# A change to a kernel

A Trainium2 kernel in Tile. Each change is traced through the code before it is run; then its result is given, and at the end why.

## The inputs

From the reference program:

~~~python
D_MODEL = 1024
BATCH = 1
SEQ = 2048
DEPTH = 2
CTX_LEN = 256
GRID_W = 64
HG_HEADS = 4
HG_DK = 64
HG_DV = 64
HG_W = HG_HEADS * HG_DV
MLA_HEADS = 4
MLA_NOPE = 128
MLA_ROPE = 64
MLA_DV = 128
MLA_Q_RANK = 256
MLA_KV_RANK = 128
MLA_QK = MLA_NOPE + MLA_ROPE
MLA_W = MLA_HEADS * MLA_DV
MLA_SCALE = MLA_QK ** -0.5
GLA_HEADS = 4
GLA_DK = 32
GLA_DV = 64
GLA_GATE_RANK = 16
GLA_TAU = 16.0
GLA_W = GLA_HEADS * GLA_DV
MIX_W = HG_W + MLA_W + GLA_W
CHUNK = 64
Q_BLOCK = 128
ROPE_BASE = 10000.0
ROPE_FREQS = MLA_ROPE // 4
NORM_EPS = 1e-6
FORGET_MIN = 1e-6
DEEPNORM_ALPHA = (2 * DEPTH) ** 0.25
DEEPNORM_BETA = (8 * DEPTH) ** -0.25
IN_SPLITS = (HG_HEADS * HG_DK, HG_HEADS * HG_DK, HG_HEADS * HG_DK, HG_W, HG_W,
             MLA_Q_RANK, MLA_KV_RANK, MLA_ROPE, MLA_W,
             GLA_HEADS * GLA_DK, GLA_HEADS * GLA_DK, GLA_W, GLA_GATE_RANK, GLA_GATE_RANK, GLA_W)
IN_W = sum(IN_SPLITS)
kernel_name = "hymba_hgrn2_mla_gla_prefix_trunk"
F32 = jnp.float32
def setup_inputs(seed: int = 0) -> dict:
    key = jax.random.key(seed)
    ks = jax.random.split(key, 19)
    def nrm(k, shape, s):
        return jax.random.normal(k, shape, F32) * s
    D = D_MODEL
    return {
        "x": nrm(ks[0], (BATCH, SEQ, D), 1.0),
        "c": nrm(ks[1], (BATCH, D), 1.0),
        "ctx": nrm(ks[2], (BATCH, CTX_LEN, D), 1.0),
        "c_ctx": nrm(ks[3], (D,), 1.0),
        "w_mod": nrm(ks[4], (DEPTH, D, 3 * D), 0.5 * D ** -0.5),
        "b_mod": nrm(ks[5], (DEPTH, 3 * D), 0.02),
        "w_in": nrm(ks[6], (DEPTH, D, IN_W), D ** -0.5),
        "w_out": nrm(ks[7], (DEPTH, MIX_W, D), DEEPNORM_BETA * MIX_W ** -0.5),
        "ln_g": 1.0 + nrm(ks[8], (DEPTH, D), 0.02),
        "ln_b": nrm(ks[9], (DEPTH, D), 0.02),
        "hg_lb_logits": nrm(ks[10], (DEPTH, 2, HG_HEADS * HG_DK), 0.5),
        "hg_norm_g": 1.0 + nrm(ks[11], (DEPTH, HG_DV), 0.02),
        "mla_q_norm_g": 1.0 + nrm(ks[12], (DEPTH, MLA_Q_RANK), 0.02),
        "mla_kv_norm_g": 1.0 + nrm(ks[13], (DEPTH, MLA_KV_RANK), 0.02),
        "mla_w_uq": nrm(ks[14], (DEPTH, MLA_Q_RANK, MLA_HEADS * MLA_QK), MLA_Q_RANK ** -0.5),
        "mla_w_ukv": nrm(ks[15], (DEPTH, MLA_KV_RANK, MLA_HEADS * (MLA_NOPE + MLA_DV)),
                          MLA_KV_RANK ** -0.5),
        "gla_w_a2": nrm(ks[16], (DEPTH, 2, GLA_GATE_RANK, GLA_HEADS * GLA_DK),
                         GLA_GATE_RANK ** -0.5),
        "gla_b_a": nrm(ks[17], (DEPTH, 2, GLA_HEADS * GLA_DK), 0.1),
        "gla_norm_g": 1.0 + nrm(ks[18], (DEPTH, GLA_DV), 0.02),
    }
def setup_inputs(seed=0):
    import zlib
    import numpy as np
    out = dict(_drawn_inputs(seed))
    spreads = {}
    factors = {'ctx': 8.0,
     'c_ctx': 8.0,
     'b_mod': 8.0,
     'hg_lb_logits': 8.0,
     'hg_norm_g': 8.0,
     'mla_q_norm_g': 8.0,
     'mla_kv_norm_g': 8.0,
     'mla_w_uq': 8.0,
     'mla_w_ukv': 3.131,
     'gla_w_a2': 6.224,
     'gla_b_a': 8.0,
     'gla_norm_g': 8.0}
    for name, (base, spread) in spreads.items():
        noise = np.random.default_rng([zlib.crc32(name.encode()), seed]).standard_normal(out[name].shape)
        drawn = base * np.exp(spread * noise) if base else spread * noise
        out[name] = __import__('jax').numpy.asarray(drawn.astype(out[name].dtype))
    for name, factor in factors.items():
        out[name] = (out[name] * factor).astype(out[name].dtype)
    return out
~~~

## The kernel

This version passes the check below. Parts that the changes do not touch are left out, as marked.

~~~python
from contextlib import ExitStack
import concourse.bass as bass
import concourse.tile as tile
from concourse import mybir
from concourse.masks import make_identity
F32 = mybir.dt.float32
F32R = mybir.dt.float32r
U8 = mybir.dt.uint8
AF = mybir.ActivationFunctionType
ALU = mybir.AluOpType
AX = mybir.AxisListType
PSUM = bass.MemoryType.PSUM
DRAM = bass.MemoryType.DRAM
P = 128
D = 1024
KD = D // P
CTX = 256
NCT = CTX // P
DEPTH = 2
TCOLS = 1024
NCOLS = 2016
ALPHA = float((2 * DEPTH) ** 0.25)
SCALE = float(192.0 ** -0.5)
EPS = 1e-6
FMIN = 1e-6
SEG = 128
def view(ap, offset, dims, parts=None):
    pd = list(ap.ap[0])
    if parts is not None:
        pd[1] = parts
    return bass.AP(ap.tensor, ap.offset + offset, [pd] + [list(d) for d in dims])
class Trunk:
    def __init__(self, ctx, tc, io, nlat):
        self.tc = tc
        self.nc = tc.nc
        self.io = io
        self.nlat = nlat
# ... lines 38 to 45 stand in the diff
            nc.scalar.copy(hi, src)
        else:
            nc.vector.tensor_copy(hi, src)
        if lo_eng == "pool":
            nc.gpsimd.tensor_tensor(lo, src, hi, op=ALU.subtract)
        else:
            nc.vector.tensor_tensor(lo, src, hi, op=ALU.subtract)
    def rsqrt(self, pool, v, n, name):
        r = pool.tile([P, n], F32, tag=name, name=name)
        self.nc.gpsimd.tensor_tensor(r, v, self.mhalf[:, :n], op=ALU.pow)
        return r
    def constants(self):
        nc, io, c = self.nc, self.io, self.cpool
        self.ident = c.tile([P, P], F32, name="ident")
        make_identity(nc, self.ident)
# ... lines 61 to 63 left out
        with self.tc.tile_pool(name="cm", bufs=1) as cm:
            mf = cm.tile([P, 6, 64], F32, name="mf")
            nc.sync.dma_start(out=mf, in_=io["lmask"])
            nc.vector.tensor_copy(self.mask, mf)
    def layer_params(self, l):
        nc, io, tc = self.nc, self.io, self.tc
        S = {}
        c = self.cpool
        S["mod"] = self.dpool.tile([2, 3 * D], F32, name=f"mod{l}")
        S["scT"] = c.tile([P, KD, 2], F32, tag="scT", bufs=2, name=f"scT{l}")
        S["shT"] = c.tile([P, KD, 2], F32, tag="shT", bufs=2, name=f"shT{l}")
        with tc.tile_pool(name=f"mp{l}", bufs=1, reuse_waits="tile") as mp, \
                tc.tile_pool(name=f"mps{l}", bufs=1, reuse_waits="tile", space=PSUM) as ps:
            cs = mp.tile([P, KD, 2], F32, name="cs")
            nc.sync.dma_start(out=cs[:, :, 0], in_=io["c"][0].rearrange("(k p) -> p k", p=P))
            nc.sync.dma_start(out=cs[:, :, 1], in_=io["c_ctx"].rearrange("(k p) -> p k", p=P))
            sg = mp.tile([P, KD, 2], F32, name="sg")
            nc.scalar.activation(sg, cs, AF.Sigmoid)
            sc = mp.tile([P, KD, 2], F32, name="sc")
            nc.vector.tensor_mul(sc, sg, cs)
            bm = mp.tile([2, 3 * D], F32, name="bm")
            nc.scalar.dma_start(out=bm, in_=io["b_mod"][l:l + 1, :].to_broadcast([2, 3 * D]))
            row = mp.tile([2, 3 * D], F32, name="row")
            wm = io["w_mod"][l].rearrange("(k p) n -> p k n", p=P)
            for nb in range(6):
                pm = ps.tile([2, 512], F32, tag="pm", bufs=2, name="pm")
                for kk in range(4):
                    w = mp.tile([P, 2, 512], F32, tag="w", bufs=6, name="w")
                    eng = nc.sync if kk % 2 else nc.scalar
# ... lines 93 to 98 left out
            pt = ps.tile([P, 2 * KD, 2], F32, name="pt")
            for j in range(2 * KD):
                nc.tensor.transpose(pt[:, j, :], row[:, j * P:(j + 1) * P], self.ident[0:2, 0:2])
            nc.vector.tensor_copy(S["shT"], pt[:, 0:KD, :])
            nc.vector.tensor_scalar(S["scT"], pt[:, KD:2 * KD, :], 1.0, None, op0=ALU.add)
            nc.sync.dma_start(out=S["mod"], in_=row)
            if l > 0:
# ... lines 106 to 118 left out
                lb = c.tile([P, 4], F32, tag="lb", name=f"lb{l}")
# ... lines 120 to 122 left out
                oml = c.tile([P, 4], F32, tag="oml", name=f"oml{l}")
# ... lines 124 to 128 left out
            nc.scalar.dma_start(out=uk, in_=io["ukT"][l].rearrange("h d r -> d h r"))
            ur = mp.tile([P, 2, 256], F32, name="ur")
            nc.scalar.dma_start(out=ur, in_=io["uqr"][l].rearrange("(b p) n -> p b n", p=P))
            S["mh"] = c.tile([P, 2, 4, P], F32R, tag="mh", name=f"mh{l}")
            S["ml"] = c.tile([P, 2, 4, P], F32R, tag="ml", name=f"ml{l}")
            for b in range(2):
                pw = ps.tile([P, 4, P], F32, tag="pm", bufs=2, name="pw")
# ... lines 136 to 138 left out
                self.split(S["mh"][:, b], S["ml"][:, b], pw)
            S["urh"] = c.tile([P, 2, 256], F32R, tag="urh", name=f"urh{l}")
            S["url"] = c.tile([P, 2, 256], F32R, tag="url", name=f"url{l}")
            self.split(S["urh"], S["url"], ur)
            S["uv"] = c.tile([P, 4, P], F32, tag="uv", name=f"uv{l}")
            nc.sync.dma_start(out=S["uv"], in_=io["uv"][l].rearrange("r (h d) -> r h d", h=4))
            S["wa2"] = c.tile([32, 2, P], F32, tag="wa2", name=f"wa2{l}")
            nc.vector.memset(S["wa2"], 0.0)
            for d in range(2):
                nc.sync.dma_start(out=S["wa2"][16 * d:16 * d + 16, d, :], in_=io["w_a2"][l, d])
            S["ba"] = c.tile([P, 2], F32, tag="ba", name=f"ba{l}")
            nc.sync.dma_start(out=S["ba"], in_=io["ba_cols"][l])
        d = self.dpool
        nt = self.nt
        S["F"] = d.tile([P, 2, 3, nt], F32, name=f"dF{l}")
        S["K"] = d.tile([P, 2, 2, nt], F32, name=f"dK{l}")
        S["GK"] = d.tile([P, nt], F32, name=f"dGK{l}")
        S["Q"] = d.tile([P, 3, nt], F32, name=f"dQ{l}")
        S["nat"] = d.tile([nt, 1536], F32, name=f"dnat{l}")
        S["cqT"] = d.tile([P, 2, nt], F32, name=f"dcq{l}")
        S["kT"] = d.tile([P, 2, nt], F32, name=f"dkT{l}")
        S["kN"] = d.tile([P, self.ntiles, P], F32, name=f"dkN{l}")
        S["sb"] = d.tile([P, self.ntiles, 2, 3, 64], F32, name=f"dsb{l}")
        S["y"] = d.tile([nt, D], F32, name=f"dy{l}")
        return S
    def xrows(self, l, t):
        if l > 0:
            return self.xs[t * P:(t + 1) * P, :]
        if t < NCT:
# ... lines 168 to 381 stand in the diff
            return slice(s * P + 64 * e, s * P + 64 * e + 64), slice(64 * e, 64 * e + 64), s, h
        r = 64 * e + 32 * (s - 2)
        return slice(2 * P + r, 2 * P + r + 32), slice(r, r + 32), 2, h
    def chunk_products(self, rp, rps, kT, vt, name):
        nc = self.nc
        pk = rps.tile([P, 3, P], F32, tag="mi", name="pk")
        for b in range(3):
            nc.tensor.transpose(pk[:, b, :], kT[:, b, :], self.ident)
        kn = rp.tile([P, 3 * P], F32, tag="kn", bufs=2, name="kn")
        nc.scalar.copy(kn, pk.rearrange("p b n -> p (b n)"))
        pu = rps.tile([P, 2, 512], F32, tag="R", name=name)
        for h in (0, 1, 4, 5, 2, 3, 6, 7):
            ksl, rows, blk, vb = self.head_rows(h)
            for c in range(2):
                cs = slice(64 * c, 64 * c + 64)
                nc.tensor.matmul(pu[rows, c, blk * 64:blk * 64 + 64], kn[cs, ksl],
                                 vt[cs, vb * 64:vb * 64 + 64], start=True, stop=True,
                                 tile_position=(64 * c, rows.start))
        return pu
    def back_states(self, S, rp, rps):
        nc = self.nc
        st = rp.tile([P, 3, 64], F32, tag="sf", bufs=4, name="stb")
        nc.vector.memset(st, 0.0)
        for t in list(range(NCT))[::-1] + list(range(NCT, self.ntiles))[::-1]:
            tk = slice(t * P, (t + 1) * P)
            f = rp.tile([P, 1 + 3 * SEG], F32, tag="fa", bufs=2, name="bf")
            nc.gpsimd.memset(f[:, 0:1], 0.0)
            nc.sync.dma_start(out=f[:, 1:].rearrange("p (b n) -> p b n", b=3), in_=S["F"][:, 1, :, tk])
            k = rp.tile([P, 3, SEG], F32, tag="ka", bufs=2, name="bk")
            nc.scalar.dma_start(out=k[:, 0:2, :], in_=S["K"][:, 1, :, tk])
            nc.scalar.dma_start(out=k[:, 2, :], in_=S["GK"][:, tk])
            vt = rp.tile([P, 512], F32, tag="vg", bufs=2, name="bv")
            nc.sync.dma_start(out=vt, in_=S["nat"][tk, 0:512])
            pe = rp.tile([P, 3 * SEG], F32, tag="qa", name="bpe")
            nc.vector.tensor_tensor_scan(pe, f[:, 0:3 * SEG], self.reset, 0.0, op0=ALU.mult, op1=ALU.max)
            tt = rp.tile([P, 3, SEG // 64], F32, tag="btt", bufs=2, name="btt")
            last = [[SEG, 3], [64, SEG // 64]]
            nc.vector.tensor_tensor(tt, view(pe[:], 63, last), view(f[:], 64, last), op=ALU.mult)
            kf = k.rearrange("p b n -> p (b n)")
            nc.vector.tensor_tensor(kf, kf, pe, op=ALU.mult)
            pu = self.chunk_products(rp, rps, k, vt, "pub")
            for c in (1, 0):
                nc.scalar.dma_start(out=S["sb"][:, t, c], in_=st)
                nst = rp.tile([P, 3, 64], F32, tag="sf", bufs=4, name="stb")
                for b in range(3):
                    nc.vector.scalar_tensor_tensor(
                        out=nst[:, b, :], in0=st[:, b, :], scalar=tt[:, b, c:c + 1],
                        in1=pu[:, c, b * 64:b * 64 + 64], op0=ALU.mult, op1=ALU.add)
                st = nst
            yield
    def recur(self, l, S, rp, rps):
        nc = self.nc
        L3 = 3 * SEG
        L4 = 4 * SEG
        st = rp.tile([P, 3, 64], F32, tag="sf", bufs=4, name="stf")
        nc.vector.memset(st, 0.0)
        for t in range(self.ntiles):
            tk = slice(t * P, (t + 1) * P)
            need = l < DEPTH - 1 or t >= NCT
            fa = rp.tile([P, 2, 3, SEG], F32, tag="fa", bufs=2, name="fa")
            nc.sync.dma_start(out=fa, in_=S["F"][:, :, :, tk])
            ka = rp.tile([P, 2, 3, SEG], F32, tag="ka", bufs=2, name="ka")
            for d in range(2):
                nc.scalar.dma_start(out=ka[:, d, 0:2, :], in_=S["K"][:, d, :, tk])
                nc.scalar.dma_start(out=ka[:, d, 2, :], in_=S["GK"][:, tk])
            vt = rp.tile([P, 1024], F32, tag="vg", bufs=2, name="vg")
            nc.sync.dma_start(out=vt, in_=S["nat"][tk, 0:1024])
            if need:
                qs = self.qs[t % 2]
                nc.sync.dma_start(out=qs[:, 0:2, :], in_=S["Q"][:, 0:2, tk])
                for e in range(2):
                    for i in range(2):
                        r = 64 * e + 32 * i
                        nc.sync.dma_start(out=qs[r:r + 32, 2 + i, :], in_=S["Q"][r:r + 32, 2, tk])
                sbt = rp.tile([P, 2, 3, 64], F32, tag="sbt", bufs=2, name="sbt")
                nc.scalar.dma_start(out=sbt, in_=S["sb"][:, t])
                qa = rp.tile([P, 2, 4, SEG], F32, tag="qa", name="qa")
                for d in range(2):
                    nc.vector.tensor_tensor(qa[:, 1 - d, 0:3, :], qs[:, 0:3, :], fa[:, d], op=ALU.mult)
                    nc.vector.tensor_tensor(qa[:, 1 - d, 3, :], qs[:, 3, :], fa[:, d, 2, :], op=ALU.mult)
                ksum = rp.tile([P, 3, SEG], F32, tag="km", bufs=2, name="ksum")
                nc.vector.tensor_tensor(ksum, ka[:, 0], ka[:, 1], op=ALU.add)
                acc = rp.tile([P, 2, 256], F32, tag="acc", bufs=2, name="acc")
            ta = fa
            for lv in range(-1, 6):
                c = 1 if lv < 0 else 1 << lv
                if need:
                    if lv < 0:
                        km = ksum
                    else:
                        km = rp.tile([P, 3, SEG], F32, tag="km", bufs=2, name="km")
                        nc.scalar.copy(km.rearrange("p b (a d c) -> p (b a) d c", d=2, c=c),
# ... lines 474 to 479 left out
                kap, tap = ka[:], ta[:]
                if lv < 5 and need:
                    kv = view(kap, 0, [[2 * c, nb], [L3 + c, 2], [1, c]])
                    nc.vector.tensor_tensor(kv, kv, view(tap, 1, [[2, nb], [lt - 1, 2], [0, c]]), op=ALU.mult)
                else:
                    kv = view(kap, 0, [[2 * c, nb], [1, c]])
                    nc.vector.tensor_tensor(kv, kv, view(tap, 1, [[2, nb], [0, c]]), op=ALU.mult)
                if need:
                    qap = qa[:]
                    nq = SEG // (2 * c)
                    for d in range(2):
                        q0 = d * (L4 + c)
                        tb = lt + 1 if d == 0 else 0
# ... lines 493 to 499 left out
                ta = tn
            pu = self.chunk_products(rp, rps, ka[:, 0], vt, "puf")
            sts = []
            for c in range(2):
# ... lines 504 to 509 left out
                st = nst
# ... lines 511 to 513 left out
    def level_scores(self, rps, km, q, c, lv, acc):
        nc = self.nc
        pa = rps.tile([P, 2, 512], F32, tag="R", name="pa")
        for sl in range(4):
            for ch in range(2):
                tk = ch * 64
# ... lines 520 to 535 left out
    def chunk_outputs(self, S, rp, rps, t, acc, qa, vt, sbt, sts):
# ... lines 537 to 540 left out
        po = rps.tile([P, 2, 512], F32, tag="R", name="po")
# ... lines 542 to 560 left out
        ss = rp.tile([P, 8], F32, tag="rss", bufs=2, name="rss")
        nc.vector.tensor_reduce(ss, sq.rearrange("p (h d) -> p h d", d=64), axis=AX.X, op=ALU.add)
        nc.vector.tensor_scalar(ss, ss, 1.0 / 64, EPS, op0=ALU.mult, op1=ALU.add)
        r = self.rsqrt(rp, ss, 8, "rrs")
        o3 = o.rearrange("p (h d) -> p h d", d=64)
        nc.vector.tensor_tensor(o3, o3, r.unsqueeze(2).to_broadcast([P, 8, 64]), op=ALU.mult)
        nc.vector.tensor_mul(o, o, vt[:, 512:1024])
        nc.sync.dma_start(out=S["y"][t * P:(t + 1) * P, 0:512], in_=o)
    def query_group(self, S, ap, aps, t):
# ... lines 570 to 572 left out
        nc.sync.dma_start(out=cq, in_=S["cqT"][:, :, t * P:t * P + 256])
        ch = ap.tile([P, 2, 256], F32R, tag="cqh", name="cqh")
        cl = ap.tile([P, 2, 256], F32R, tag="cql", name="cql")
        self.split(ch, cl, cq)
        G["qh"], G["ql"] = [], []
        for hp in range(2):
# ... lines 579 to 587 left out
                        n += 1
            self.split(qh, ql, pq)
            G["qh"].append(qh)
            G["ql"].append(ql)
        G["rh"], G["rl"] = [], []
        for j in range(2):
            pr = aps.tile([P, 256], F32, tag="mi", name="pr")
            tk = slice(j * P, (j + 1) * P)
            n = 0
            for b in range(2):
                for c, w in ((ch, S["urh"]), (ch, S["url"]), (cl, S["urh"])):
                    nc.tensor.matmul(pr, c[:, b, tk], w[:, b, :], start=(n == 0), stop=(n == 5))
                    n += 1
# ... lines 601 to 607 stand in the diff
            pt = aps.tile([P, 4, P], F32, tag="mi", name="ptq")
            for h in range(4):
                nc.tensor.transpose(pt[:, h, :], qn[:, h].rearrange("p i f -> p (i f)"), self.ident)
            rh = ap.tile([P, 4, P], F32R, tag="rh", bufs=3, name="rh")
            rl = ap.tile([P, 4, P], F32R, tag="rl", bufs=3, name="rl")
            self.split(rh, rl, pt)
            G["rh"].append(rh)
            G["rl"].append(rl)
        return G
    def attend(self, S, K, ap, aps, G, t, j):
        nc = self.nc
        nk = CTX if t < NCT else self.nt
        nch = nk // P
        tk = slice(j * P, (j + 1) * P)
        mg = ap.tile([P, 512], F32, tag="mg", bufs=2, name="mg")
        nc.sync.dma_start(out=mg, in_=S["nat"][t * P:(t + 1) * P, 1024:1536])
        ym = ap.tile([P, 512], F32, tag="ym", bufs=2, name="ym")
        for hp in range(2):
            pexp, rinv = [], []
            for i in range(2):
                h = 2 * hp + i
                sx = ap.tile([P, self.nt], F32, tag="sx", bufs=3, name="sx")
                mx = ap.tile([P, 8], F32, tag="mx", bufs=2, name="mx")
                nb = 0
                for s in range(0, nk, 512):
                    n = min(512, nk - s)
                    pss = aps.tile([P, 512], F32, tag="s", bufs=2, name="pss")
                    ks = slice(s, s + n)
                    nc.tensor.matmul(pss[:, :n], G["qh"][hp][:, i, tk], K["cth"][:, ks], start=True, stop=False)
                    nc.tensor.matmul(pss[:, :n], G["qh"][hp][:, i, tk], K["ctl"][:, ks], start=False, stop=False)
                    nc.tensor.matmul(pss[:, :n], G["ql"][hp][:, i, tk], K["cth"][:, ks], start=False, stop=False)
                    nc.tensor.matmul(pss[:, :n], G["rh"][j][:, h, :], K["ks"][:, ks], start=False, stop=False)
                    nc.tensor.matmul(pss[:, :n], G["rl"][j][:, h, :], K["ks"][:, ks], start=False, stop=True)
                    nc.vector.tensor_scalar(sx[:, ks], pss[:, :n], SCALE, None, op0=ALU.mult, op1=ALU.max,
                                            accum_out=mx[:, nb:nb + 1])
                    nb += 1
                nm = ap.tile([P, 1], F32, tag="nm", bufs=2, name="nm")
                if nb > 1:
                    nc.vector.tensor_reduce(nm, mx[:, :nb], axis=AX.X, op=ALU.max)
# ... lines 647 to 656 left out
            def weigh(kc, ph, pl):
                for c in range(2):
                    ks = slice((kc + c) * P, (kc + c + 1) * P)
                    nc.tensor.matmul(oc, K["cnh"][:, ks], ph[:, c, :], start=(kc + c == 0), stop=False)
                    nc.tensor.matmul(oc, K["cnl"][:, ks], ph[:, c, :], start=False, stop=False)
                for c in range(2):
                    ks = slice((kc + c) * P, (kc + c + 1) * P)
                    nc.tensor.matmul(oc, K["cnh"][:, ks], pl[:, c, :], start=False, stop=(kc + c == nch - 1))
            held = None
            for kc in range(0, nch, 2):
                pt = aps.tile([P, 2, 2, P], F32, tag="pt", bufs=2, name="ptp")
# ... lines 668 to 689 left out
    def mix(self, l, S):
        nc, tc = self.nc, self.tc
        with tc.tile_pool(name=f"ap{l}", bufs=1, reuse_waits="tile") as ap, tc.tile_pool(name=f"rp{l}", bufs=1, reuse_waits="tile") as rp, \
                tc.tile_pool(name=f"aps{l}", bufs=1, reuse_waits="tile", space=PSUM) as ps:
# ... lines 694 to 703 left out
                nc.vector.tensor_tensor(K["ks"][64:128, ks], raw[1][64:128, ks], K["ks"][64:128, ks],
                                        op=ALU.subtract)
# ... lines 706 to 742 left out
    def output(self, l, S):
        nc, io, tc = self.nc, self.io, self.tc
        last = l == DEPTH - 1
        with tc.tile_pool(name=f"op{l}", bufs=1, reuse_waits="tile") as op, \
                tc.tile_pool(name=f"ops{l}", bufs=1, reuse_waits="tile", space=PSUM) as ps:
# ... lines 748 to 761 left out
            for t in range(NCT if last else 0, self.ntiles):
                who = 1 if t < NCT else 0
# ... lines 764 to 766 left out
                xt = op.tile([P, D], F32, tag="xt", bufs=2, name="xto")
# ... lines 768 to 770 left out
                for q in range(2):
                    pt = ps.tile([P, 4, P], F32, tag="tr", bufs=3, name="pty")
# ... lines 773 to 777 left out
                for n in range(2):
                    cs = slice(n * 512, (n + 1) * 512)
                    pz = ps.tile([P, 512], F32, tag="pz", bufs=4, name="pzo")
# ... lines 781 to 786 left out
                st = op.tile([P, 2, 6], F32, tag="sto", bufs=2, name="sto")
                for i in range(2):
                    nc.vector.bn_stats(st[:, i, :], z[:, i * 512:(i + 1) * 512])
                mv = op.tile([P, 2], F32, tag="mvo", bufs=2, name="mvo")
                nc.vector.bn_aggr(mv, st)
                ve = op.tile([P, 1], F32, tag="veo", bufs=2, name="veo")
                nc.vector.tensor_scalar(ve, mv[:, 1:2], EPS, None, op0=ALU.add)
                rs = self.rsqrt(op, ve, 1, "rso")
                nc.vector.scalar_tensor_tensor(out=z, in0=z, scalar=mv[:, 0:1], in1=lng,
                                               op0=ALU.subtract, op1=ALU.mult)
                nc.vector.scalar_tensor_tensor(out=z, in0=z, scalar=rs, in1=lnb, op0=ALU.mult, op1=ALU.add)
                if last:
                    nc.sync.dma_start(out=io["out"][0][(t - NCT) * P:(t - NCT + 1) * P, :], in_=z)
                else:
                    nc.sync.dma_start(out=self.xs_next[rows, :], in_=z)
    def run(self):
        tc = self.tc
        self.xs = None
        for l in range(DEPTH):
# ... lines 806 to 808 left out
            if l < DEPTH - 1:
                self.xs_next = self.dpool.tile([self.nt, D], F32, name=f"xs{l}")
            self.output(l, S)
            if l < DEPTH - 1:
                self.xs = self.xs_next
def host_arrays(i):
    import numpy as np
    g = {k: np.asarray(v) for k, v in i.items()}
    depth = g["w_in"].shape[0]
    nlat = g["x"].shape[1]
    cuts = np.cumsum([0, 256, 256, 256, 256, 256, 256, 128, 64, 512, 128, 128, 256, 16, 16, 256])
    names = ["hq", "hff", "hfb", "hi", "hgate", "mcq", "mckv", "mkr", "mgate", "gq", "gk", "gv", "gaf", "gab", "ggate"]
    col = {n: np.arange(cuts[j], cuts[j + 1]) for j, n in enumerate(names)}
    def heads(a, b):
        r = []
        for e in range(2):
            for s in range(4):
                h, src = (2 * s + e, a) if s < 2 else (2 * e + s - 2, b)
                r.append(src[64 * h:64 * h + 64])
        return np.concatenate(r)
# ... lines 829 to 835 stand in the diff
    hg, gl = g["hg_norm_g"], g["gla_norm_g"]
    lb = g["hg_lb_logits"].reshape(depth, 2, 2, 128)
    f = np.float32
    pos_r = np.repeat(np.arange(nlat // 64, dtype=f), 64)
    pos_c = np.tile(np.arange(64, dtype=f), nlat // 64)
    inv = f(1.0) / (f(10000.0) ** (np.arange(16, dtype=f) / f(16)))
    ang = (np.stack([pos_r, pos_c], -1)[:, :, None] * inv).astype(np.float64)
    cs, sn = np.cos(ang).astype(f), np.sin(ang).astype(f)
    j = np.arange(64)
    masks = []
    for lv in range(6):
        c = 1 << lv
        same = (j[:, None] // (2 * c)) == (j[None, :] // (2 * c))
        masks.append(same & ((j[:, None] // c) != (j[None, :] // c)))
    mask = np.stack(masks, 1).astype(np.float32)
    arrays = {
        "x": g["x"], "c": g["c"], "ctx": g["ctx"], "c_ctx": g["c_ctx"], "w_mod": g["w_mod"], "b_mod": g["b_mod"],
        "w_in": g["w_in"][:, :, order], "w_out": g["w_out"][:, yorder, :], "ln_g": g["ln_g"], "ln_b": g["ln_b"],
        "lb_cols": lb.transpose(3, 0, 1, 2).reshape(128, depth, 4),
        "gcat": np.concatenate([hg, hg, gl, gl, hg, hg, gl, gl], 1),
        "gq": g["mla_q_norm_g"], "gkv": g["mla_kv_norm_g"],
# ... lines 857 to 859 left out
        "rope": np.stack([np.stack([cs, cs], 2).reshape(nlat, 64), np.stack([-sn, sn], 2).reshape(nlat, 64)], 1),
# ... lines 861 to 863 left out
def build(nc, arrays, nlat):
    io = {}
    for name, a in arrays.items():
        io[name] = nc.dram_tensor(f"in_{name}_dram", a.shape, mybir.dt.from_np(a.dtype), kind="ExternalInput").ap()
    io["out"] = nc.dram_tensor("out_0_dram", (1, nlat, D), F32, kind="ExternalOutput").ap()
    with tile.TileContext(nc) as tc, ExitStack() as ctx:
        Trunk(ctx, tc, io, nlat).run()
# ... lines 871 to 878 left out
~~~

## The check

Each version is built for the chip and then run in the instruction-level simulator with its race detector on. The run must end, and the outputs must be finite and agree with the reference within bounds. A version can fail by a data race, a semaphore race, a deadlock, NaN or inf, wrong values, a read of memory that it has not written, or a refusal by the build. The simulator fills memory that was never written with NaN and refuses most reads of bytes that still belong to an earlier tile. Tile gives a tile its slot at its first write; tiles of one tag take their slots in the order in which the code first writes them, while other ready work may be reordered; a deadlock over slots is found when the kernel is built. The race detector takes semaphore waits and drains, with what follows from them, as order. Queue order serves between TensorE's matmuls and transposes, except in the row-tile case below; on another engine it does not order a compute instruction's write after an earlier compute instruction's read, whatever the distance. It also counts as data races, when nothing orders them, two engines on one PSUM bank and 32-partition quadrant, reads included; two matmuls from different row tiles of one tiling mode into one bank and quadrant; and two Pool instructions in which different Q7 cores both read or both write the same 16 partitions, the cores being counted from each operand's start partition. A wait on an engine's compute instruction covers its earlier compute instructions. Most reads of SBUF or PSUM bytes last written under another tensor's name are refused, padding included.

## Change 1, to the kernel above

~~~diff
--- before.py
+++ after.py
@@ -38,8 +38,13 @@
         self.nt = CTX + nlat
         self.ntiles = self.nt // P
         self.cpool = ctx.enter_context(tc.tile_pool(name="cpool", bufs=1))
+        self.npool = 0
         self.dpool = ctx.enter_context(tc.tile_pool(name="dpool", bufs=1, space=DRAM))
         self.constants()
+    def pool(self, ctx, psum=False):
+        self.npool += 1
+        kw = dict(space=PSUM) if psum else {}
+        return ctx.enter_context(self.tc.tile_pool(name=f"pool{self.npool}", bufs=1, reuse_waits="tile", **kw))
     def split(self, hi, lo, src, hi_eng="act", lo_eng="dve"):
         nc = self.nc
         if hi_eng == "act":
@@ -168,214 +173,222 @@
             return self.io["ctx"][0][t * P:(t + 1) * P, :]
         return self.io["x"][0][(t - NCT) * P:(t - NCT + 1) * P, :]
     def project(self, l, S):
-        nc, io, tc = self.nc, self.io, self.tc
-        TBT = 6
-        blocks = []
-        t = 0
-        while t < self.ntiles:
-            n = min(TBT, self.ntiles - t)
-            blocks.append((t, n))
-            t += n
-        with tc.tile_pool(name=f"pp{l}", bufs=1, reuse_waits="tile") as pp, \
-                tc.tile_pool(name=f"pps{l}", bufs=1, reuse_waits="tile", space=PSUM) as ps:
+        nc, io = self.nc, self.io
+        with ExitStack() as ctx:
+            R = {nm: self.pool(ctx) for nm in ("h", "ln", "w", "lat", "out")}
+            ps = self.pool(ctx, psum=True)
             for nm, n in (("gcat", 512), ("gq", 256), ("gkv", 128)):
-                S[nm] = pp.tile([P, n], F32, name=nm)
+                S[nm] = R["out"].tile([P, n], F32, name=nm)
                 nc.scalar.dma_start(out=S[nm], in_=io[nm][l:l + 1, :].to_broadcast([P, n]))
-            for t0, n in blocks:
-                self.project_block(l, S, pp, ps, t0, n)
-    def project_block(self, l, S, pp, ps, t0, ntl):
+            npair = self.ntiles // 2
+            for p0 in range(0, npair, 3):
+                self.project_block(l, S, R, ps, list(range(p0, min(p0 + 3, npair))))
+    def normed_pair(self, l, S, R, ps, pr):
+        nc = self.nc
+        ln = R["ln"]
+        who = 1 if 2 * pr < NCT else 0
+        xn = []
+        for j in range(2):
+            xt = ln.tile([P, D], F32, tag="xt", bufs=3, name="xt")
+            nc.sync.dma_start(out=xt, in_=self.xrows(l, 2 * pr + j))
+            st = ln.tile([P, 2, 6], F32, tag="st", bufs=2, name="st")
+            for i in range(2):
+                nc.vector.bn_stats(st[:, i, :], xt[:, i * 512:(i + 1) * 512])
+            mv = ln.tile([P, 2], F32, tag="mv", bufs=2, name="mv")
+            nc.vector.bn_aggr(mv, st)
+            ve = ln.tile([P, 1], F32, tag="ve", bufs=2, name="ve")
+            nc.vector.tensor_scalar(ve, mv[:, 1:2], EPS, None, op0=ALU.add)
+            rs = self.rsqrt(ln, ve, 1, "rs")
+            nc.vector.tensor_scalar(xt, xt, mv[:, 0:1], rs, op0=ALU.subtract, op1=ALU.mult)
+            xn.append(xt)
+        hf = ln.tile([P, KD, 256], F32, tag="hf", name="hf")
+        for kp in range(KD // 2):
+            pt = ps.tile([P, 2, 2, P], F32, tag="tr", bufs=2, name="pt")
+            for i in range(2):
+                k = 2 * kp + i
+                for j in range(2):
+                    nc.tensor.transpose(pt[:, i, j, :], xn[j][:, k * P:(k + 1) * P], self.ident)
+            for i in range(2):
+                k = 2 * kp + i
+                nc.scalar.activation(hf[:, k, :], pt[:, i].rearrange("p j n -> p (j n)"), AF.Identity,
+                                     bias=S["shT"][:, k, who:who + 1], scale=S["scT"][:, k, who:who + 1])
+        hh = R["h"].tile([P, KD, 256], F32R, tag="hh", bufs=4, name="hh")
+        hl = R["h"].tile([P, KD, 256], F32R, tag="hl", bufs=4, name="hl")
+        self.split(hh, hl, hf, hi_eng="dve")
+        return hh, hl
+    def project_block(self, l, S, R, ps, pairs):
         nc, io = self.nc, self.io
-        TB = ntl * P
-        TBM = 6 * P
-        hh = pp.tile([P, KD, TBM], F32R, tag="hh", name="hh")
-        hl = pp.tile([P, KD, TBM], F32R, tag="hl", name="hl")
-        for pr in range(ntl // 2):
-            who = 1 if t0 + 2 * pr < NCT else 0
-            xn = []
-            for j in range(2):
-                t = t0 + 2 * pr + j
-                xt = pp.tile([P, D], F32, tag="xt", bufs=3, name="xt")
-                nc.sync.dma_start(out=xt, in_=self.xrows(l, t))
-                st = pp.tile([P, 2, 6], F32, tag="st", bufs=2, name="st")
-                for i in range(2):
-                    nc.vector.bn_stats(st[:, i, :], xt[:, i * 512:(i + 1) * 512])
-                mv = pp.tile([P, 2], F32, tag="mv", bufs=2, name="mv")
-                nc.vector.bn_aggr(mv, st)
-                ve = pp.tile([P, 1], F32, tag="ve", bufs=2, name="ve")
-                nc.vector.tensor_scalar(ve, mv[:, 1:2], EPS, None, op0=ALU.add)
-                rs = self.rsqrt(pp, ve, 1, "rs")
-                nc.vector.tensor_scalar(xt, xt, mv[:, 0:1], rs, op0=ALU.subtract, op1=ALU.mult)
-                xn.append(xt)
-            hf = pp.tile([P, KD, 256], F32, tag="hf", name="hf")
-            for kp in range(KD // 2):
-                pt = ps.tile([P, 2, 2, P], F32, tag="tr", bufs=2, name="pt")
-                for i in range(2):
-                    k = 2 * kp + i
-                    for j in range(2):
-                        nc.tensor.transpose(pt[:, i, j, :], xn[j][:, k * P:(k + 1) * P], self.ident)
-                for i in range(2):
-                    k = 2 * kp + i
-                    nc.scalar.activation(hf[:, k, :], pt[:, i].rearrange("p j n -> p (j n)"), AF.Identity,
-                                         bias=S["shT"][:, k, who:who + 1],
-                                         scale=S["scT"][:, k, who:who + 1])
-            cols = slice(pr * 256, pr * 256 + 256)
-            self.split(hh[:, :, cols], hl[:, :, cols], hf, hi_eng="dve")
+        h = {pr: self.normed_pair(l, S, R, ps, pr) for pr in pairs}
+        need = [pr for pr in pairs if l < DEPTH - 1 or 2 * pr >= NCT]
         wsrc = io["w_in"][l].rearrange("(k p) n -> p k n", p=P)
         def weights(c0, n):
-            wh = pp.tile([P, KD, 512], F32R, tag="wh", bufs=2, name="wh")
-            wl = pp.tile([P, KD, 512], F32R, tag="wl", bufs=2, name="wl")
-            for kk in range(4):
-                w = pp.tile([P, 2, 512], F32, tag="wraw", bufs=3, name="wraw")
-                eng = nc.sync if kk % 2 else nc.scalar
-                eng.dma_start(out=w[:, :, :n], in_=wsrc[:, 2 * kk:2 * kk + 2, c0:c0 + n])
-                ks = slice(2 * kk, 2 * kk + 2)
+            wh = R["w"].tile([P, KD, 256], F32R, tag="wh", bufs=2, name="wh")
+            wl = R["w"].tile([P, KD, 256], F32R, tag="wl", bufs=2, name="wl")
+            for kk in range(2):
+                w = R["w"].tile([P, 4, 256], F32, tag="wraw", bufs=3, name="wraw")
+                ks = slice(4 * kk, 4 * kk + 4)
+                (nc.sync if kk else nc.scalar).dma_start(out=w[:, :, :n], in_=wsrc[:, ks, c0:c0 + n])
                 self.split(wh[:, ks, :n], wl[:, ks, :n], w[:, :, :n], lo_eng="pool")
             return wh, wl
-        wh, wl = weights(TCOLS + 1536, 480)
-        zaT = pp.tile([32, TBM], F32, tag="zaT", name="zaT")
-        for j in range(ntl):
-            pj = self.nat_matmul(ps, hh, hl, wh, wl, j, 480)
-            self.latents(l, S, pp, ps, pj, t0 + j, zaT[:, j * P:(j + 1) * P])
-        self.gla_decay(S, pp, ps, zaT, t0 * P, TB)
-        subs = [(s, min(384, TB - s)) for s in range(0, TB, 384)]
-        tsl = slice(t0 * P, t0 * P + TB)
-        def stage():
-            return pp.tile([P, TBM], F32, tag="stg", bufs=3, name="stg")
-        def t_matmul(wh, wl, b, s, n):
-            pj = ps.tile([P, 512], F32, tag="pj", bufs=4, name="pj")
-            w = slice(b * P, (b + 1) * P)
-            for k in range(KD):
-                nc.tensor.matmul(pj[:, :n], wh[:, k, w], hh[:, k, s:s + n], start=(k == 0), stop=False)
-                nc.tensor.matmul(pj[:, :n], wh[:, k, w], hl[:, k, s:s + n], start=False, stop=False)
-                nc.tensor.matmul(pj[:, :n], wl[:, k, w], hh[:, k, s:s + n], start=False, stop=(k == KD - 1))
+        def natural(pr, w, n):
+            pj = ps.tile([P, 2, 256], F32, tag="pj", bufs=4, name="pj")
+            for j in range(2):
+                tk = slice(j * P, (j + 1) * P)
+                for k in range(KD):
+                    for a, b in ((0, 0), (0, 1), (1, 0)):
+                        nc.tensor.matmul(pj[:, j, :n], h[pr][a][:, k, tk], w[b][:, k, :n],
+                                         start=(k == 0 and a + b == 0), stop=(k == KD - 1 and a == 1))
             return pj
-        for g in range(2):
-            wh, wl = weights(g * 512, 512)
-            for b in range(4):
-                cb = g * 4 + b
-                sa = stage()
-                sb = stage() if 2 <= cb < 6 else None
-                for s, n in subs:
-                    pj = t_matmul(wh, wl, b, s, n)
-                    o = sa[:, s:s + n]
-                    if cb < 2:
-                        nc.scalar.activation(o, pj[:, :n], AF.Silu)
-                    elif cb < 6:
-                        nc.scalar.activation(o, pj[:, :n], AF.Sigmoid)
-                        nc.scalar.activation(sb[:, s:s + n], pj[:, :n], AF.Sigmoid, scale=-1.0)
-                    elif cb == 6:
-                        nc.scalar.mul(o, pj[:, :n], float(32.0 ** -0.5))
-                    else:
-                        nc.vector.tensor_copy(o, pj[:, :n])
-                if cb < 2:
-                    nc.sync.dma_start(out=S["Q"][:, cb, tsl], in_=sa[:, :TB])
-                elif cb < 6:
-                    d, bl = (cb - 2) // 2, cb % 2
-                    col = 2 * d + bl
+        def transposed(pr, w):
+            pj = ps.tile([P, 2, 256], F32, tag="pj", bufs=4, name="pj")
+            for j in range(2):
+                cs = slice(j * P, (j + 1) * P)
+                for k in range(KD):
+                    for a, b in ((0, 0), (1, 0), (0, 1)):
+                        nc.tensor.matmul(pj[:, j, :], w[b][:, k, cs], h[pr][a][:, k, :],
+                                         start=(k == 0 and a + b == 0), stop=(k == KD - 1 and b == 1))
+            return pj
+        def stage(i=0):
+            return R["out"].tile([P, 2, 256], F32, tag="stg", bufs=4, name="stg")
+        w = weights(TCOLS + 1536, 224)
+        zaT = R["lat"].tile([32, 3, 256], F32, tag="zaT", name="zaT")
+        for i, pr in enumerate(pairs):
+            self.key_latents(S, R["lat"], ps, natural(pr, w, 224), pr, zaT[:, i, :])
+        self.gla_decay(S, R["lat"], ps, zaT, pairs)
+        w = weights(TCOLS + 1760, 256)
+        for pr in need:
+            self.query_latents(S, R["lat"], ps, natural(pr, w, 256), pr)
+        for g in range(4):
+            w = weights(g * 256, 256)
+            for pr in (need if g == 0 else pairs):
+                tk = slice(pr * 256, pr * 256 + 256)
+                pj = transposed(pr, w)
+                o = stage()
+                if g == 0:
+                    nc.scalar.activation(o, pj, AF.Silu)
+                    nc.sync.dma_start(out=S["Q"][:, 0:2, tk], in_=o)
+                elif g < 3:
+                    d = g - 1
+                    o2 = stage()
+                    nc.scalar.activation(o, pj, AF.Sigmoid)
+                    nc.scalar.activation(o2, pj, AF.Sigmoid, scale=-1.0)
                     if "lb" in S:
-                        nc.vector.tensor_scalar(sa[:, :TB], sa[:, :TB], S["oml"][:, col:col + 1],
-                                                S["lb"][:, col:col + 1], op0=ALU.mult, op1=ALU.add)
-                        nc.vector.tensor_scalar(sb[:, :TB], sb[:, :TB], S["oml"][:, col:col + 1], None,
-                                                op0=ALU.mult)
-                    nc.vector.tensor_scalar(sa[:, :TB], sa[:, :TB], FMIN, None, op0=ALU.max)
-                    nc.sync.dma_start(out=S["F"][:, d, bl, tsl], in_=sa[:, :TB])
-                    nc.scalar.dma_start(out=S["K"][:, d, bl, tsl], in_=sb[:, :TB])
-                elif cb == 6:
-                    nc.sync.dma_start(out=S["Q"][:, 2, tsl], in_=sa[:, :TB])
+                        for b in range(2):
+                            col = 2 * d + b
+                            nc.vector.tensor_scalar(o[:, b], o[:, b], S["oml"][:, col:col + 1],
+                                                    S["lb"][:, col:col + 1], op0=ALU.mult, op1=ALU.add)
+                            nc.vector.tensor_scalar(o2[:, b], o2[:, b], S["oml"][:, col:col + 1], None, op0=ALU.mult)
+                    nc.vector.tensor_scalar(o, o, FMIN, None, op0=ALU.max)
+                    nc.sync.dma_start(out=S["F"][:, d, 0:2, tk], in_=o)
+                    nc.scalar.dma_start(out=S["K"][:, d, 0:2, tk], in_=o2)
                 else:
-                    nc.sync.dma_start(out=S["GK"][:, tsl], in_=sa[:, :TB])
-        for g in range(3):
-            wh, wl = weights(TCOLS + g * 512, 512)
-            for j in range(ntl):
-                t = t0 + j
-                pj = self.nat_matmul(ps, hh, hl, wh, wl, j, 512)
-                o = pp.tile([P, 512], F32, tag="sn", bufs=3, name="sn")
-                if g == 0:
+                    nc.scalar.mul(o[:, 0], pj[:, 0], float(32.0 ** -0.5))
+                    nc.scalar.copy(o[:, 1], pj[:, 1])
+                    nc.sync.dma_start(out=S["Q"][:, 2, tk], in_=o[:, 0])
+                    nc.scalar.dma_start(out=S["GK"][:, tk], in_=o[:, 1])
+        for g in range(6):
+            w = weights(TCOLS + g * 256, 256)
+            for pr in (pairs if g < 2 else need):
+                pj = natural(pr, w, 256)
+                o = stage()
+                if g < 2:
                     nc.vector.tensor_copy(o, pj)
                 else:
                     nc.scalar.activation(o, pj, AF.Silu)
-                    if g == 1:
-                        nc.vector.tensor_mul(o, o, S["gcat"])
-                nc.sync.dma_start(out=S["nat"][t * P:(t + 1) * P, g * 512:(g + 1) * 512], in_=o)
-    def nat_matmul(self, ps, hh, hl, wh, wl, j, n):
-        nc = self.nc
-        pj = ps.tile([P, 512], F32, tag="pj", bufs=4, name="pj")
-        tk = slice(j * P, (j + 1) * P)
-        for k in range(KD):
-            nc.tensor.matmul(pj[:, :n], hh[:, k, tk], wh[:, k, :n], start=(k == 0), stop=False)
-            nc.tensor.matmul(pj[:, :n], hh[:, k, tk], wl[:, k, :n], start=False, stop=False)
-            nc.tensor.matmul(pj[:, :n], hl[:, k, tk], wh[:, k, :n], start=False, stop=(k == KD - 1))
-        return pj
-    def rope(self, pool, out, src, t, nh):
-        nc = self.nc
-        tbl = pool.tile([P, 2, 64], F32, tag="ropt", bufs=2, name="ropt")
-        nc.scalar.dma_start(out=tbl, in_=self.io["rope"][(t - NCT) * P:(t - NCT + 1) * P, :, :])
-        ct, sn = tbl[:, 0, :], tbl[:, 1, :]
+                    if g < 4:
+                        gc = S["gcat"][:, (g - 2) * 256:(g - 1) * 256]
+                        nc.vector.tensor_tensor(o, o, gc.unsqueeze(1).to_broadcast([P, 2, 256]), op=ALU.mult)
+                dst = S["nat"][pr * 256:pr * 256 + 256, g * 256:(g + 1) * 256]
+                nc.sync.dma_start(out=dst.rearrange("(j p) n -> p j n", p=P), in_=o)
+    def rope(self, pool, out, src, t, per_tile):
+        nc = self.nc
+        n = src.shape[1]
+        nt = n if per_tile else 1
+        tbl = pool.tile([P, 2, 2, 64], F32, tag="ropt", bufs=2, name="ropt")
+        r0 = (t - NCT) * P
+        nc.scalar.dma_start(out=tbl[:, :, 0:nt, :],
+                            in_=self.io["rope"][r0:r0 + nt * P].rearrange("(j p) c f -> p c j f", p=P))
+        def table(c):
+            return tbl[:, c, 0:nt, :] if per_tile else tbl[:, c, 0:1, :].to_broadcast([P, n, 64])
         ta = pool.tile([P, 4, 64], F32, tag="ropa", bufs=2, name="ropa")
         tb = pool.tile([P, 4, 64], F32, tag="ropb", bufs=2, name="ropb")
-        nc.vector.tensor_tensor(ta[:, :nh, :], src, ct.unsqueeze(1).to_broadcast([P, nh, 64]), op=ALU.mult)
-        s4 = src.rearrange("p h (a b f) -> p h a b f", a=2, b=2)
-        t4 = tb[:, :nh, :].rearrange("p h (a b f) -> p h a b f", a=2, b=2)
-        n4 = sn.rearrange("p (a b f) -> p a b f", a=2, b=2)
-        for b in range(2):
-            for a in range(2):
-                nc.vector.tensor_tensor(t4[:, :, a, b, :], s4[:, :, a, 1 - b, :],
-                                        n4[:, a, b, :].unsqueeze(1).to_broadcast([P, nh, 16]), op=ALU.mult)
+        nc.vector.tensor_tensor(ta[:, :n, :], src, table(0), op=ALU.mult)
+        sn = table(1)
+        for a in range(2):
+            for b in range(2):
+                d = slice(32 * a + 16 * b, 32 * a + 16 * b + 16)
+                o = slice(32 * a + 16 * (1 - b), 32 * a + 16 * (1 - b) + 16)
+                nc.vector.tensor_tensor(tb[:, :n, d], src[:, :, o], sn[:, :, d], op=ALU.mult)
         for i in range(2):
-            nc.vector.tensor_tensor(out[:, :, i, :], ta[:, :nh, :], tb[:, :nh, :], op=ALU.add)
-    def latents(self, l, S, pp, ps, pj, t, zaT):
-        nc = self.nc
-        jk = pp.tile([P, 256], F32, tag="jk", name="jk")
-        ss = pp.tile([P, 2], F32, tag="ss", bufs=2, name="ss")
-        nc.scalar.activation(jk, pj[:, 0:256], AF.Square, accum_out=ss[:, 0:1])
-        nc.scalar.activation(jk[:, 0:128], pj[:, 256:384], AF.Square, accum_out=ss[:, 1:2])
-        v = pp.tile([P, 2], F32, tag="ssv", bufs=2, name="ssv")
-        nc.vector.tensor_scalar(v[:, 0:1], ss[:, 0:1], 1.0 / 256, EPS, op0=ALU.mult, op1=ALU.add)
-        nc.vector.tensor_scalar(v[:, 1:2], ss[:, 1:2], 1.0 / 128, EPS, op0=ALU.mult, op1=ALU.add)
-        r = self.rsqrt(pp, v, 2, "rs2")
-        nt = pp.tile([P, 512], F32, tag="ltn", bufs=2, name="ltn")
-        nc.vector.scalar_tensor_tensor(out=nt[:, 0:256], in0=pj[:, 0:256], scalar=r[:, 0:1], in1=S["gq"],
-                                       op0=ALU.mult, op1=ALU.mult)
-        nc.vector.scalar_tensor_tensor(out=nt[:, 256:384], in0=pj[:, 256:384], scalar=r[:, 1:2], in1=S["gkv"],
-                                       op0=ALU.mult, op1=ALU.mult)
-        kd = nt[:, 384:512].rearrange("p (h i f) -> p h i f", h=1, i=2)
-        kr = pj[:, 384:448].rearrange("p (h f) -> p h f", h=1)
+            nc.vector.tensor_tensor(out[:, :, i, :], ta[:, :n, :], tb[:, :n, :], op=ALU.add)
+    def rms(self, pool, pj, n, tag):
+        nc = self.nc
+        jk = pool.tile([P, 256], F32, tag="jk", name="jk")
+        ss = pool.tile([P, 2], F32, tag="ss", bufs=2, name="ss")
+        for j in range(2):
+            nc.scalar.activation(jk[:, :n], pj[:, j, 0:n], AF.Square, accum_out=ss[:, j:j + 1])
+        nc.vector.tensor_scalar(ss, ss, 1.0 / n, EPS, op0=ALU.mult, op1=ALU.add)
+        return self.rsqrt(pool, ss, 2, tag)
+    def key_latents(self, S, pp, ps, pj, pr, zaT):
+        nc = self.nc
+        t = 2 * pr
+        r = self.rms(pp, pj, 128, "rsk")
+        cn = pp.tile([P, 2, P], F32, tag="ltn", bufs=2, name="ltn")
+        for j in range(2):
+            nc.vector.scalar_tensor_tensor(out=cn[:, j, :], in0=pj[:, j, 0:128], scalar=r[:, j:j + 1], in1=S["gkv"],
+                                           op0=ALU.mult, op1=ALU.mult)
+        kd = pp.tile([P, 2, 2, 64], F32, tag="lkd", bufs=2, name="lkd")
         if t >= NCT:
-            self.rope(pp, kd, kr, t, 1)
+            self.rope(pp, kd, pj[:, :, 128:192], t, True)
         else:
             for i in range(2):
-                nc.vector.tensor_copy(kd[:, :, i, :], kr)
-        zn = pp.tile([P, 32], F32, tag="zn", bufs=2, name="zn")
-        nc.vector.tensor_copy(zn, pj[:, 448:480])
+                nc.vector.tensor_copy(kd[:, :, i, :], pj[:, :, 128:192])
+        zn = pp.tile([P, 2, 32], F32, tag="zn", bufs=2, name="zn")
+        nc.vector.tensor_copy(zn, pj[:, :, 192:224])
         pt = ps.tile([P, 4, P], F32, tag="tr", bufs=2, name="ptl")
-        for i in range(4):
-            nc.tensor.transpose(pt[:, i, :], nt[:, i * P:(i + 1) * P], self.ident)
-        pz = ps.tile([32, P], F32, tag="tz", name="pz")
-        nc.tensor.transpose(pz, zn, self.ident)
-        tk = slice(t * P, (t + 1) * P)
+        pz = ps.tile([32, 2, P], F32, tag="tz", name="pz")
+        for j in range(2):
+            nc.tensor.transpose(pt[:, j, :], cn[:, j, :], self.ident)
+            nc.tensor.transpose(pt[:, 2 + j, :], kd[:, j].rearrange("p i f -> p (i f)"), self.ident)
+            nc.tensor.transpose(pz[:, j, :], zn[:, j, :], self.ident)
         tt = pp.tile([P, 4, P], F32, tag="ltt", bufs=2, name="ltt")
         nc.scalar.copy(tt, pt)
-        nc.scalar.dma_start(out=S["cqT"][:, :, tk], in_=tt[:, 0:2, :])
-        nc.sync.dma_start(out=S["kT"][:, :, tk], in_=tt[:, 2:4, :])
-        nc.sync.dma_start(out=S["kN"][:, t, :], in_=nt[:, 256:384])
-        nc.scalar.copy(zaT, pz)
-    def gla_decay(self, S, pp, ps, zaT, tok0, TB):
-        nc = self.nc
+        nc.scalar.copy(zaT, pz.rearrange("p j n -> p (j n)"))
+        tk = slice(pr * 256, pr * 256 + 256)
+        nc.sync.dma_start(out=S["kT"][:, :, tk], in_=tt.rearrange("p (c j) n -> p c (j n)", c=2))
+        nc.scalar.dma_start(out=S["kN"][:, t:t + 2, :], in_=cn)
+    def query_latents(self, S, pp, ps, pj, pr):
+        nc = self.nc
+        r = self.rms(pp, pj, 256, "rsq")
+        cn = pp.tile([P, 2, 256], F32, tag="lqn", name="lqn")
+        for j in range(2):
+            nc.vector.scalar_tensor_tensor(out=cn[:, j, :], in0=pj[:, j, :], scalar=r[:, j:j + 1], in1=S["gq"],
+                                           op0=ALU.mult, op1=ALU.mult)
+        pt = ps.tile([P, 2, 2, P], F32, tag="tr", bufs=2, name="ptl")
+        for b in range(2):
+            for j in range(2):
+                nc.tensor.transpose(pt[:, b, j, :], cn[:, j, b * P:(b + 1) * P], self.ident)
+        tt = pp.tile([P, 2, 256], F32, tag="ltt", bufs=2, name="ltt")
+        nc.scalar.copy(tt, pt.rearrange("p b j n -> p b (j n)"))
+        nc.scalar.dma_start(out=S["cqT"][:, :, pr * 256:pr * 256 + 256], in_=tt)
+    def gla_decay(self, S, pp, ps, zaT, pairs):
+        nc = self.nc
+        n = len(pairs)
         for d in range(2):
-            xs = pp.tile([P, 6 * P], F32, tag="stg", bufs=3, name="gxs")
-            ab = pp.tile([P, 6 * P], F32, tag="stg", bufs=3, name="gab")
-            for s in range(0, TB, 384):
-                n = min(384, TB - s)
-                px = ps.tile([P, 512], F32, tag="pj", bufs=4, name="px")
-                nc.tensor.matmul(px[:, :n], S["wa2"][:, d, :], zaT[:, s:s + n], start=True, stop=True)
-                nc.vector.tensor_scalar(xs[:, s:s + n], px[:, :n], S["ba"][:, d:d + 1], None, op0=ALU.add)
-            x, a = xs[:, :TB], ab[:, :TB]
+            xs = pp.tile([P, 3, 256], F32, tag="gxs", name="gxs")
+            a = pp.tile([P, 3, 256], F32, tag="gab", name="gab")
+            for i in range(n):
+                px = ps.tile([P, 256], F32, tag="pj", bufs=4, name="px")
+                nc.tensor.matmul(px, S["wa2"][:, d, :], zaT[:, i, :], start=True, stop=True)
+                nc.vector.tensor_scalar(xs[:, i, :], px, S["ba"][:, d:d + 1], None, op0=ALU.add)
+            x, a = xs[:, :n, :], a[:, :n, :]
             nc.vector.scalar_tensor_tensor(out=a, in0=x, scalar=-1.0, in1=x, op0=ALU.mult, op1=ALU.max)
             nc.scalar.activation(a, a, AF.Exp, scale=-1.0)
             nc.scalar.activation(a, a, AF.Ln, bias=1.0)
             nc.vector.scalar_tensor_tensor(out=a, in0=x, scalar=0.0, in1=a, op0=ALU.min, op1=ALU.subtract)
             nc.scalar.activation(a, a, AF.Exp, scale=1.0 / 16.0)
-            nc.sync.dma_start(out=S["F"][:, d, 2, tok0:tok0 + TB], in_=a)
+            dst = S["F"][:, d, 2, pairs[0] * 256:(pairs[-1] + 1) * 256]
+            nc.sync.dma_start(out=dst.rearrange("p (i n) -> p i n", n=256), in_=a)
     def head_rows(self, h):
         e, s = divmod(h, 4)
         if s < 2:
@@ -601,7 +614,7 @@
             qn = ap.tile([P, 4, 2, 64], F32, tag="qn", name="qn")
             src = pr.rearrange("p (h f) -> p h f", h=4)
             if t >= NCT:
-                self.rope(ap, qn, src, t + j, 4)
+                self.rope(ap, qn, src, t + j, False)
             else:
                 for i in range(2):
                     nc.vector.tensor_copy(qn[:, :, i, :], src)
@@ -829,7 +842,7 @@
     order = np.concatenate([
         col["hq"], col["hff"], col["hfb"], col["gq"], col["gk"],
         heads(col["hi"], col["gv"]), heads(col["hgate"], col["ggate"]), col["mgate"],
-        col["mcq"], col["mckv"], col["mkr"], col["gaf"], col["gab"]])
+        col["mckv"], col["mkr"], col["gaf"], col["gab"], col["mcq"]])
     yorder = np.concatenate([heads(np.arange(256), np.arange(768, 1024)), np.arange(256, 768)])
     uq = g["mla_w_uq"].reshape(depth, 256, 4, 192)
     ukv = g["mla_w_ukv"].reshape(depth, 128, 4, 256)
~~~

### Trace

**Step 1. The hunks.**
- `__init__`/`pool`: a counter and a helper that opens numbered pools with `reuse_waits="tile"`.
- `project`: five SBUF pools and one PSUM pool. The work goes by pairs of tiles, three pairs per block.
- `normed_pair`: layernorm, transposes and split into per-pair `hh`/`hl` (`bufs=4`).
- `project_block`: a `need` list, 256-column weights, and `natural`/`transposed` into `pj` `[P,2,256]`. DMAs go to `Q`, `F`, `K`, `GK`, `nat`.
- `rope`: two-tile table and a `per_tile` flag.
- `rms`, `key_latents`, `query_latents`: the former `latents`, divided in two.
- `gla_decay`: per-pair columns, own tags `gxs`, `gab`.
- `query_group`: the `rope` call passes `False`.
- `host_arrays`: `mcq` moves to the end of the column order.

**Step 2. Space.** Bytes per partition: `h` 2·4·8192 = 65536. `ln` 3·4096 + 8192, about 20.7 K. `w` 4·8192 + 3·4096 = 45056. `lat` about 27 K. `out` 3584 + 4·2048 = 11776. The sum is near 170 K. The removed pool held 49152 for `hh`/`hl`, 65536 for `wh`/`wl`, and about 70 K more, so the footprint shrinks. PSUM: `tr` 2, `pj` 4, `tz` 1 (`[32,2,128]` fp32 = 1024 B), which is 7 of 8 banks.

**Step 3. Column order.** The T part is 256·3 + 128·2 = 1024. The natural part starts there: 512 + 512 + 512 = 1536, then `mckv` 128, `mkr` 64, `gaf` 16, `gab` 16 = 224, so `mcq` starts at TCOLS+1760. That equals `weights(TCOLS + 1760, 256)`. Inside the 224, slices 0:128, 128:192 and 192:224 match `key_latents`. For `g`=1,2 the forget blocks give `col = 2*d+b`, as before. The values agree.

**Step 4. Two accumulation groups in one bank.** Does the second `start` in `pj` damage the first? In `natural`, j=0 runs k=0..7 with (0,0),(0,1),(1,0), 24 matmuls, the first with start and the last with a==1 carrying stop. Only then does j=1 start. The Trainium skill's PSUM page says `first_mm` clears bits and not data, so the finished j=0 half survives. `transposed` orders (0,0),(1,0),(0,1) and stops on b==1, also last. No partial sum is open across the second start.

**Step 5. Slots.** Could `hh` with four slots lock up? Block 0 writes pairs 0,1,2. Block 1 writes pair 3 into the fourth, and pair 4 needs pair 0's slot, whose last reader is block 0's `g`=5 `natural`, earlier in the code. Block 2 is the same. `xt` has three slots and a pair holds two. `stg` has four and an iteration holds at most two. `zaT` has one slot, read by `gla_decay` before the next block writes it. No wait points forward.

**Step 6. Latents.** `pt` slots are 0,1 = `cn` of j=0,1 and 2,3 = `kd`. `tt.rearrange("p (c j) n -> p c (j n)", c=2)` gives c=0 the latent and c=1 the rotary key, matching `kT`. `S["kN"][:, t:t + 2, :]` takes `cn` `[P,2,P]`. `zaT[:, i, :]` receives 256 columns at partitions 0-31. `rms` divides by n = 128 or 256 as before. These close.

**Step 7. Rope.** The table DMA is `"(j p) c f -> p c j f"`. For a key pair the DRAM steps are p 128, c 64, j 16384, f 1, against a contiguous SBUF row. That needs four dimensions if the descriptors keep them apart. No printed DMA of the passing kernel needs four irreducible ones. The Trainium skill gives no dimension limit for a plain DMA, so this remains an open build risk. The arithmetic is sound: `tb` at d multiplies the partner half o by `sn` at d, as the earlier 1-b indexing did. Each DVE operation has one PSUM input (`src`) and one SBUF table.

**Step 8. What `need` skips.** In layer 0 `need` equals `pairs`. In layer 1 `[pr for pr in pairs if l < DEPTH - 1 or 2 * pr >= NCT]` drops pair 0 (0 >= 2 is false). Skipped for rows 0..255 are `cqT`, `Q[:, 0:2]`, and `nat` for `g`=2..5, which is columns 512..1535. `S["nat"]` is made anew per layer (`name=f"dnat{l}"`), so layer 0's values are not there.

**Step 9. Who reads the skipped bytes?** `Q` in `recur` is loaded under `if need:`, with `t >= NCT` in layer 1, so it is safe. `back_states` loads `S["nat"][tk, 0:512]`, written by `g`=0,1 for all pairs, so it is safe too. `recur`, however, runs `for t in range(self.ntiles)` and before `if need:` issues `nc.sync.dma_start(out=vt, in_=S["nat"][tk, 0:1024])`. For l=1, t=0 that reads rows 0..127, columns 0..1023. Columns 512..1023 were never written by any instruction. t=1 repeats it on rows 128..255. From t=2 on, pair 1 and later are complete.

**Step 10. Is the load narrowed elsewhere?** No hunk touches `recur`; the last hunks are `query_group` and `host_arrays`. The removed code looped `for g in range(3)` over all `ntl` tiles, so it wrote those columns. The garbage half of `vt` has only `vt[:, 512:1024]` in `chunk_outputs` as a printed consumer. `chunk_products` uses `vb * 64` within the first 512. The NaN therefore should not reach an output. The DMA itself still reads unwritten DRAM.

**Step 11. Other readers.** `attend` loads `nat` rows 1024:1536 for the tile it serves; whether layer 1 calls it for t<2 stands in left-out lines of `mix`. `output` in the last layer starts at `NCT`.

**Step 12. Weighing.** The certain finding is the layer-1 load of `nat` columns 512..1023 for context tiles, met on every schedule. The alternatives are a build refusal of the four-dimensional rope table load, or a pass if a mere copy of unwritten DRAM goes unnoticed. The forecast is a refused read of never-written memory at layer 1, t=0 of `recur`.

Verdict before the run: it reads memory that it has not written, or goes out of bounds (chance of passing: 22 in 100).

### Result

The version produced NaN or inf.

~~~text
NonfiniteError: dnat1_23872 has 65536 nan elements, 50%
~~~

## Trying a fix

Step 9 found it. `dnat1` is layer 1's `S["nat"]`, and 65536 is 128 rows by the skipped columns 512..1023, half of the 128 by 1024 load into `vt`. The repair must limit that load to 0:512 where `need` is false, which keeps the skipped projections.

~~~diff
--- before.py
+++ after.py
@@ -459,5 +459,6 @@
                 nc.scalar.dma_start(out=ka[:, d, 2, :], in_=S["GK"][:, tk])
             vt = rp.tile([P, 1024], F32, tag="vg", bufs=2, name="vg")
-            nc.sync.dma_start(out=vt, in_=S["nat"][tk, 0:1024])
+            nv = 1024 if need else 512
+            nc.sync.dma_start(out=vt[:, :nv], in_=S["nat"][tk, 0:nv])
             if need:
                 qs = self.qs[t % 2]
~~~

For t = 0 and 1 of layer 1 the load now takes only columns written by `g` = 0 and 1, all that `chunk_products` needs. The gate half stays unwritten in `vt`; its printed reader, `chunk_outputs`, likely runs only under `need`. Space is unchanged. The remaining risk is that `mix` still calls `query_group` or `attend` for layer 1 context tiles, or that a race was hidden behind the first message. Chance of passing: 86 in 100.

The patched version passed the check.

The run confirms that limiting the load removes the read, and it showed no second fault; the patched version was not run on a chip. This is a cure: the read itself is gone, no order is added, and the skipped projections stay skipped. No overlap is given up, and the printed code shows no other place to mend. The call of `chunk_outputs` stands in left-out lines, but a read of the unwritten gate half for a context tile of layer 1 would have failed the check, so the pass bears out that none is made.

## Why change 1 failed

The deciding rule is in the check's text: never-written memory holds NaN, and the failing run shows it applied to a plain load, whether or not the loaded bytes are used. Before the change the lines were protected by `for g in range(3)` over all `ntl` tiles, which wrote every column of `nat`. By the code, a chip would copy stale bytes that nobody uses.

The trace in hindsight. Steps 8 and 9 found the dropped pair and the load that was not narrowed. Step 12's "refused read of never-written memory" gave the wrong form: the load was reported for its NaN elements. Its idea that a mere copy might go unnoticed is refuted by the message. Step 7's "Each DVE operation has one PSUM input (`src`)" is false: the final adds take `ta` and `tb`, both in SBUF. The patched version settles step 7's doubt about the rope load, which builds. Step 5's "whose last reader is block 0's `g`=5 `natural`" holds only in layer 0: in layer 1 `need` drops pair 0, so its last reader is the `g`=1 `natural`, which is still earlier in the code. Step 11's "rows 1024:1536" is a slip: `S["nat"][t * P:(t + 1) * P, 1024:1536]` takes columns 1024 to 1535. Step 11 otherwise rested on left-out lines of `mix`; the patched version shows no fault there under this check. Step 10 rightly expected that the unused half reaches no output.

To carry over. When a change skips producing part of a tensor for some tiles, list every read of that tensor, loads included, and check that each one outside the same condition touches only bytes that are still written, even where the extra bytes are never used.
